# Loading all of the PEER query projection ahead of use into idle SBUF regions, with the sub-keys and the second normalised token block rescheduled to make room

A Trainium2 kernel in raw Bass, reviewed for correctness before it was run.

## The reference

~~~python
import jax, jax.numpy as jnp
from jax import lax
import numpy as np
D_MODEL = 2048
BATCH = 1
SEQ = 256
DEPTH = 1
CHUNK = 64
EPS = 1e-6
GLA_HEADS = 4
GLA_WIDTH = D_MODEL // 2
GLA_DV = GLA_WIDTH // GLA_HEADS
GLA_DK = GLA_DV // 2
GLA_QK = GLA_HEADS * GLA_DK
GLA_GATE_RANK = 16
GLA_TAU = 16.0
MLSTM_HEADS = 4
MLSTM_WIDTH = D_MODEL - GLA_WIDTH
MLSTM_DV = MLSTM_WIDTH // MLSTM_HEADS
MLSTM_DK = MLSTM_DV // 2
MLSTM_QK = MLSTM_HEADS * MLSTM_DK
CONV_WIDTH = 4
IN_SPLITS = (GLA_QK, GLA_QK, GLA_WIDTH, GLA_WIDTH, GLA_GATE_RANK,
             MLSTM_QK, MLSTM_QK, MLSTM_WIDTH, MLSTM_WIDTH, MLSTM_HEADS, MLSTM_HEADS)
IN_COLS = sum(IN_SPLITS)
PEER_HEADS = 8
N_KEYS = 128
N_EXPERTS = N_KEYS * N_KEYS
PEER_QDIM = 256
PEER_TOPK = 16
PEER_BLOCK = 128
PLE_DIM = 256
kernel_name = "hybrid_gla_mlstm_peer_ple"
def rmsnorm(x, g):
    xf = x.astype(jnp.float32)
    y = xf * lax.rsqrt(jnp.mean(xf * xf, axis=-1, keepdims=True) + EPS)
    return (y * g.astype(jnp.float32)).astype(x.dtype)
def head_rmsnorm(h, g, n_heads):
    b, s, w = h.shape
    hh = h.reshape(b, s, n_heads, w // n_heads)
    hh = hh * lax.rsqrt(jnp.mean(hh * hh, axis=-1, keepdims=True) + EPS)
    return hh.reshape(b, s, w) * g.astype(jnp.float32)
def split_cols(proj):
    out, start = [], 0
    for n in IN_SPLITS:
        out.append(proj[..., start:start + n])
        start += n
    return out
def to_chunks(t, n_heads):
    b, s, w = t.shape
    t = t.reshape(b, s // CHUNK, CHUNK, n_heads, w // n_heads)
    return t.transpose(1, 0, 3, 2, 4).astype(jnp.float32)
def from_chunks(t):
    nc, b, h, l, d = t.shape
    return t.transpose(1, 0, 3, 2, 4).reshape(b, nc * l, h * d)
def gates_to_chunks(t):
    b, s, h = t.shape
    return t.reshape(b, s // CHUNK, CHUNK, h).transpose(1, 0, 3, 2).astype(jnp.float32)
def causal_dwconv(x, w, bias):
    out = lax.conv_general_dilated(
        x, w[:, None, :].astype(x.dtype), window_strides=(1,),
        padding=[(CONV_WIDTH - 1, 0)],
        dimension_numbers=('NWC', 'WIO', 'NWC'),
        feature_group_count=x.shape[-1])
    return out + bias.astype(x.dtype)
def gla_chunked(q, k, v, log_a):
    mask = jnp.tril(jnp.ones((CHUNK, CHUNK), dtype=bool))
    nb, nh = q.shape[1], q.shape[2]
    def step(state, inp):
        qc, kc, vc, gc = inp
        b = jnp.cumsum(gc, axis=2)
        diff = b[:, :, :, None, :] - b[:, :, None, :, :]
        decay = jnp.exp(jnp.where(mask[:, :, None], diff, -jnp.inf))
        scores = jnp.sum(qc[:, :, :, None, :] * kc[:, :, None, :, :] * decay, axis=-1)
        o = scores @ vc + jnp.einsum('bhid,bhdv->bhiv', qc * jnp.exp(b), state)
        b_last = b[:, :, -1, :]
        k_dec = kc * jnp.exp(b_last[:, :, None, :] - b)
        state = jnp.exp(b_last)[..., None] * state + jnp.einsum('bhjd,bhjv->bhdv', k_dec, vc)
        return state, o
    s0 = jnp.zeros((nb, nh, GLA_DK, GLA_DV), jnp.float32)
    _, o = lax.scan(step, s0, (q, k, v, log_a))
    return o
def mlstm_chunked(q, k, v, ig, logf):
    mask = jnp.tril(jnp.ones((CHUNK, CHUNK), dtype=bool))
    nb, nh = q.shape[1], q.shape[2]
    def step(carry, inp):
        c_st, n_st, m_st = carry
        qc, kc, vc, ic, fc = inp
        f_cum = jnp.cumsum(fc, axis=-1)
        dmat = jnp.where(mask, f_cum[..., :, None] - f_cum[..., None, :] + ic[..., None, :], -jnp.inf)
        inter = f_cum + m_st[..., None]
        m_row = jnp.maximum(jnp.max(dmat, axis=-1), inter)
        w = jnp.exp(dmat - m_row[..., None])
        s = jnp.einsum('bhid,bhjd->bhij', qc, kc) * w
        w_inter = jnp.exp(inter - m_row)
        num = s @ vc + w_inter[..., None] * jnp.einsum('bhid,bhdv->bhiv', qc, c_st)
        den = jnp.sum(s, axis=-1) + w_inter * jnp.einsum('bhid,bhd->bhi', qc, n_st)
        h = num / jnp.maximum(jnp.abs(den), jnp.exp(-m_row))[..., None]
        f_last = f_cum[..., -1]
        wlog = f_last[..., None] - f_cum + ic
        m_new = jnp.maximum(f_last + m_st, jnp.max(wlog, axis=-1))
        wk = jnp.exp(wlog - m_new[..., None])
        carry_dec = jnp.exp(f_last + m_st - m_new)
        c_st = carry_dec[..., None, None] * c_st + jnp.einsum('bhj,bhjd,bhjv->bhdv', wk, kc, vc)
        n_st = carry_dec[..., None] * n_st + jnp.einsum('bhj,bhjd->bhd', wk, kc)
        return (c_st, n_st, m_new), h
    init = (jnp.zeros((nb, nh, MLSTM_DK, MLSTM_DV), jnp.float32),
            jnp.zeros((nb, nh, MLSTM_DK), jnp.float32),
            jnp.zeros((nb, nh), jnp.float32))
    _, h = lax.scan(step, init, (q, k, v, ig, logf))
    return h
def token_mixers(xn, w_in, gla_gate_up, gla_gate_bias, gla_norm, conv_w, conv_b,
                 igate_bias, fgate_bias, mlstm_norm, w_out):
    gq, gk, gv, gg, glr, mq, mk, mv, mo, mi, mf = split_cols(xn @ w_in)
    log_a = jax.nn.log_sigmoid((glr @ gla_gate_up + gla_gate_bias).astype(jnp.float32)) / GLA_TAU
    o_gla = gla_chunked(to_chunks(gq, GLA_HEADS) * (GLA_DK ** -0.5), to_chunks(gk, GLA_HEADS),
                        to_chunks(gv, GLA_HEADS), to_chunks(log_a, GLA_HEADS))
    y_gla = head_rmsnorm(from_chunks(o_gla), gla_norm, GLA_HEADS) * jax.nn.silu(gg.astype(jnp.float32))
    qk = jax.nn.silu(causal_dwconv(jnp.concatenate([mq, mk], axis=-1), conv_w, conv_b))
    mq_c, mk_c = qk[..., :MLSTM_QK], qk[..., MLSTM_QK:]
    ig = gates_to_chunks(mi + igate_bias)
    logf = jax.nn.log_sigmoid(gates_to_chunks(mf + fgate_bias))
    h = mlstm_chunked(to_chunks(mq_c, MLSTM_HEADS), to_chunks(mk_c, MLSTM_HEADS) * (MLSTM_DK ** -0.5),
                      to_chunks(mv, MLSTM_HEADS), ig, logf)
    y_m = jax.nn.sigmoid(mo.astype(jnp.float32)) * head_rmsnorm(from_chunks(h), mlstm_norm, MLSTM_HEADS)
    y = jnp.concatenate([y_gla, y_m], axis=-1).astype(xn.dtype)
    return y @ w_out
def peer_ffn(xn, w_query, sub_keys, expert_u, expert_v):
    b, s, d = xn.shape
    xt = xn.reshape(-1, PEER_BLOCK, d)
    def block(xb):
        q = (xb @ w_query).reshape(PEER_BLOCK, PEER_HEADS, 2, PEER_QDIM // 2).astype(jnp.float32)
        sc = jnp.einsum('thpd,hpkd->thpk', q, sub_keys.astype(jnp.float32))
        sv, si = lax.top_k(sc, PEER_TOPK)
        cand = (sv[:, :, 0, :, None] + sv[:, :, 1, None, :]).reshape(PEER_BLOCK, PEER_HEADS, PEER_TOPK * PEER_TOPK)
        cidx = (si[:, :, 0, :, None] * N_KEYS + si[:, :, 1, None, :]).reshape(PEER_BLOCK, PEER_HEADS, PEER_TOPK * PEER_TOPK)
        top_s, pos = lax.top_k(cand, PEER_TOPK)
        idx = jnp.take_along_axis(cidx, pos, axis=-1)
        g = jax.nn.softmax(top_s, axis=-1)
        a = jax.nn.gelu(jnp.einsum('thkd,td->thk', expert_u[idx], xb).astype(jnp.float32))
        return jnp.einsum('thk,thkd->td', (g * a).astype(xb.dtype), expert_v[idx])
    return lax.map(block, xt).reshape(b, s, d)
def setup_inputs(seed: int = 0) -> dict:
    key = jax.random.key(seed)
    ks = jax.random.split(key, 24)
    f32 = jnp.float32
    def nrm(k, shape, scale):
        return jax.random.normal(k, shape, f32) * scale
    def gain(k, shape):
        return 1.0 + 0.02 * jax.random.normal(k, shape, f32)
    return {
        "x": nrm(ks[0], (BATCH, SEQ, D_MODEL), 1.0),
        "p": nrm(ks[1], (DEPTH, BATCH, SEQ, PLE_DIM), 1.0),
        "norm_mix": gain(ks[2], (DEPTH, D_MODEL)),
        "w_in": nrm(ks[3], (DEPTH, D_MODEL, IN_COLS), D_MODEL ** -0.5),
        "gla_gate_up": nrm(ks[4], (DEPTH, GLA_GATE_RANK, GLA_QK), GLA_GATE_RANK ** -0.5),
        "gla_gate_bias": nrm(ks[5], (DEPTH, GLA_QK), 0.1),
        "gla_norm": gain(ks[6], (DEPTH, GLA_WIDTH)),
        "mlstm_conv_w": nrm(ks[7], (DEPTH, CONV_WIDTH, 2 * MLSTM_QK), CONV_WIDTH ** -0.5),
        "mlstm_conv_b": nrm(ks[8], (DEPTH, 2 * MLSTM_QK), 0.02),
        "mlstm_igate_bias": nrm(ks[9], (DEPTH, MLSTM_HEADS), 0.1),
        "mlstm_fgate_bias": 3.0 + 3.0 * jax.random.uniform(ks[10], (DEPTH, MLSTM_HEADS), f32),
        "mlstm_norm": gain(ks[11], (DEPTH, MLSTM_WIDTH)),
        "w_out": nrm(ks[12], (DEPTH, GLA_WIDTH + MLSTM_WIDTH, D_MODEL), (GLA_WIDTH + MLSTM_WIDTH) ** -0.5),
        "norm_ffn": gain(ks[13], (DEPTH, D_MODEL)),
        "peer_query": nrm(ks[14], (DEPTH, D_MODEL, PEER_HEADS * PEER_QDIM), D_MODEL ** -0.5),
        "peer_sub_keys": nrm(ks[15], (DEPTH, PEER_HEADS, 2, N_KEYS, PEER_QDIM // 2), (PEER_QDIM // 2) ** -0.5),
        "peer_u": nrm(ks[16], (DEPTH, N_EXPERTS, D_MODEL), D_MODEL ** -0.5),
        "peer_v": nrm(ks[17], (DEPTH, N_EXPERTS, D_MODEL), 0.5),
        "norm_ple": gain(ks[18], (DEPTH, D_MODEL)),
        "w_ple": nrm(ks[19], (DEPTH, PLE_DIM, D_MODEL), PLE_DIM ** -0.5),
        "w_ple_gate": nrm(ks[20], (DEPTH, D_MODEL, D_MODEL), D_MODEL ** -0.5),
        "norm_final": gain(ks[21], (D_MODEL,)),
    }
def reference(x, p, norm_mix, w_in, gla_gate_up, gla_gate_bias, gla_norm, mlstm_conv_w,
              mlstm_conv_b, mlstm_igate_bias, mlstm_fgate_bias, mlstm_norm, w_out, norm_ffn,
              peer_query, peer_sub_keys, peer_u, peer_v, norm_ple, w_ple, w_ple_gate, norm_final):
    h = x
    for i in range(DEPTH):
        h = h + token_mixers(rmsnorm(h, norm_mix[i]), w_in[i], gla_gate_up[i], gla_gate_bias[i],
                             gla_norm[i], mlstm_conv_w[i], mlstm_conv_b[i], mlstm_igate_bias[i],
                             mlstm_fgate_bias[i], mlstm_norm[i], w_out[i])
        h = h + peer_ffn(rmsnorm(h, norm_ffn[i]), peer_query[i], peer_sub_keys[i], peer_u[i], peer_v[i])
        gate = jax.nn.sigmoid(rmsnorm(h, norm_ple[i]) @ w_ple_gate[i])
        h = h + gate * (p[i] @ w_ple[i])
    return rmsnorm(h, norm_final)
_drawn_inputs = setup_inputs
def setup_inputs(seed=0):
    import zlib
    import numpy as np
    out = dict(_drawn_inputs(seed))
    spreads = {}
    factors = {'gla_norm': 24.06,
     'mlstm_conv_b': 3.103,
     'mlstm_igate_bias': 64.0,
     'mlstm_norm': 26.463,
     'norm_ple': 200.0,
     'norm_final': 21.194,
     'norm_ffn': 9.271}
    for name, (base, spread) in spreads.items():
        noise = np.random.default_rng([zlib.crc32(name.encode()), seed]).standard_normal(out[name].shape)
        drawn = base * np.exp(spread * noise) if base else spread * noise
        out[name] = __import__('jax').numpy.asarray(drawn.astype(out[name].dtype))
    for name, factor in factors.items():
        out[name] = (out[name] * factor).astype(out[name].dtype)
    return out
~~~

## The kernel before

This version passed the check below.

Parts that the change does not touch are left out, as marked.

~~~python
from contextlib import ExitStack
import concourse.bass as bass
from concourse import mybir
F32 = mybir.dt.float32
F32R = mybir.dt.float32r
BF16 = mybir.dt.bfloat16
I32 = mybir.dt.int32
U32 = mybir.dt.uint32
U8 = mybir.dt.uint8
ALU = mybir.AluOpType
ACT = mybir.ActivationFunctionType
AXX = mybir.AxisListType.X
P = 128
def build(nc, x, p, norm_mix, w_in, gate_up, gate_bias, gla_norm, conv_w, conv_b, ig_bias, fg_bias,
          mlstm_norm, w_out, norm_ffn, peer_query, sub_keys, peer_u, peer_v, norm_ple, w_ple,
          w_ple_gate, norm_final, out):
    _, S, D = x.shape
    NB = S // P
    KT = D // P
    CW = 512
    NQ = 4
    KQ = KT // NQ
    EPS = 1e-6
    RANK, GQK = gate_up.shape[1:]
    H = 4
    DK = GQK // H
    DV = gla_norm.shape[1] // H
    W2 = H * DV
    TAU = 16.0
    KSC = float(DK) ** -0.5
    CONV = conv_w.shape[1]
    PH, NK = sub_keys.shape[1], sub_keys.shape[3]
    TOPK = 16
    G = NB * PH
    PLE = p.shape[3]
    LEVELS = P.bit_length() - 1
    DEEP = 4
    NEG = -3.0e38
    BIG = 1.0e30
    GLR = 2 * GQK + 2 * W2
    C2 = GLR + RANK
    GATES = C2 + 2 * GQK + 2 * W2
    NSM = RANK + 2 * H
    NA = (GLR + GATES - C2) // CW
    ND = D // CW
    gB, gG = NA, NA + ND
    def slices(w):
        v = w.rearrange("(q k p) n -> q p k n", k=KQ, p=P)
        return [v[q] for q in range(NQ)]
    ctx = ExitStack()
    with ctx:
        KB = 1024
        def at(name, shape, dt, off):
            return nc.alloc_sbuf_tensor_at(name, shape, dt, offset=off)
        base, top = 16512, 229344
# ... lines 56 to 80 left out
        NPAR = 4 * KT + 4 + CONV * 8 + 8
# ... lines 82 to 112 left out
        mixer_end = used[0]
        stack = at("stack", [NPAR, P], F32, off_q)
        wsm = at("wsm", [P, KT, NSM], F32, off_q + 16 * KB)
        wsm_hl = at("wsm_hl", [P, KT, 2 * NSM], F32R, off_q + 18 * KB)
        it_i = at("it_i", [P, P], I32, off_q + 22 * KB)
        it_p = at("it_p", [P, P], I32, off_q + 22 * KB + 512)
        it_x = at("it_x", [P, P], I32, off_q + 23 * KB)
        it_s = at("it_s", [P, P], I32, off_q + 23 * KB + 512)
        it_u = at("it_u", [P, P], F32, off_q + 22 * KB)
        used[0] = scope
        xn2 = next_to("xn2", [P, NB, D], F32)
        off_tq = used[0]
        t_q = next_to("t_q", [P, KT, S], F32)
        wple = at("wple", [P, PLE // P, D], F32, off_tq)
        off_u = used[0]
        u_ring = next_to("u_ring", [P, DEEP, D], F32)
        keys = at("keys", [P, 2 * PH, P], F32, off_u)
        gt = at("gt", [P, 2, NB, CW], F32, off_u)
        ple01 = at("ple01", [P, 2, NB, CW], F32, scope)
        junk_g = [xn2[:, 1, :], u_ring[:, 1, :]]
        hn = u_ring[:, 2:4, :]
        off_qt = used[0]
        qt = next_to("qt", [P, 4, S], F32)
        pin = at("pin", [P, NB, PLE], F32, off_qt)
        pt = at("pt", [P, PLE // P, S], F32, off_qt + 2 * KB)
        ple23 = at("ple23", [P, 2, NB, CW], F32, used[0])
        keyst = next_to("keyst", [P, 2 * PH, P], F32)
        s2 = next_to("s2", [P, 2, NK], F32)
        wk = next_to("wk", [P, 2, NK], F32)
# ... lines 142 to 164 left out
        def pair(name):
            return ctx.enter_context(nc.psum_tensor(name, [P, 2 * CW], F32))
        acc = [pair("acc0"), pair("acc1")]
        mix = [pair("mix0"), pair("mix1")]
        def sem(name):
            return ctx.enter_context(nc.semaphore(name))
        x_in = [sem(f"x_in{b}") for b in range(NB)]
        par_in, wsm_in, gup_in, gb_in = sem("par_in"), sem("wsm_in"), sem("gup_in"), sem("gb_in")
        keys_in, nffn_in, nfin_in, p_in, wple_in = (sem(n) for n in ("keys_in", "nffn_in", "nfin_in", "p_in", "wple_in"))
        raw_in = [sem(f"raw_in{q}") for q in range(NQ)]
        hi_done, lo_done, slice_used = sem("hi_done"), sem("lo_done"), sem("slice_used")
        acc_free = [sem(f"acc_free{i}") for i in range(2)]
        mix_ready = sem("mix_ready")
        mix_free = [sem(f"mix_free{i}") for i in range(2)]
        const_ready, mask_ready = sem("const_ready"), sem("mask_ready")
        tf_ready, thi_done, tlo_done = sem("tf_ready"), sem("thi_done"), sem("tlo_done")
        ssq_ready, var_ready, sqrt_ready = sem("ssq_ready"), sem("var_ready"), sem("sqrt_ready")
        src_ready = sem("src_ready")
        smw_hi, smw_lo, sm_ready, smt_ready = sem("smw_hi"), sem("smw_lo"), sem("sm_ready"), sem("smt_ready")
        abs_ready, softp = sem("abs_ready"), sem("softp")
        diff_ready, decay_ready, qk_ready = sem("diff_ready"), sem("decay_ready"), sem("qk_ready")
        st_ready = sem("st_ready")
        hsq_ready, hvar_ready, hsqrt_ready = sem("hsq_ready"), sem("hvar_ready"), sem("hsqrt_ready")
        tap0_ready, conv_ready, silu_ready, rows_ready = (
            sem(n) for n in ("tap0_ready", "conv_ready", "silu_ready", "rows_ready"))
        out_copied = sem("out_copied")
        expo_ready, wexp_ready = sem("expo_ready"), sem("wexp_ready")
        denr_ready = sem("denr_ready")
        keyst_ready = sem("keyst_ready")
        tq_ready, q_used = sem("tq_ready"), sem("q_used")
        q_ready, qt_ready = sem("q_ready"), sem("qt_ready")
        score_ready, score_taken = sem("score_ready"), sem("score_taken")
        rs_ready = sem("rs_ready")
        xn2_ready, h_ready, h_chunk = sem("xn2_ready"), sem("h_ready"), sem("h_chunk")
        idx_ready, idx_taken, idx_moved = sem("idx_ready"), sem("idx_taken"), sem("idx_moved")
        u_in = [sem(f"u_in{i}") for i in range(DEEP)]
        v_in = [sem(f"v_in{i}") for i in range(DEEP)]
        v_free_dve = sem("v_free_dve")
        u_free, v_free = sem("u_free"), sem("v_free")
        top_ready, gelu_ready, w_ready, diag_ready = sem("top_ready"), sem("gelu_ready"), sem("w_ready"), sem("diag_ready")
        exp_ready = sem("exp_ready")
        peer_ready, peer_taken = sem("peer_ready"), sem("peer_taken")
# ... lines 207 to 215 left out
        M = {n: i for i, n in enumerate(names)}
# ... lines 217 to 230 left out
        def item(phase, i):
            return (i % 2, i // 2) if phase in "AB" else (i // 2, i % 2)
        small_t = y[0:2 * NSM, 0, 0:S]
        def src_blocks(phase):
            return {"A": h, "B": y, "G": h}[phase]
        def part(t, phase, i):
            b, kh = item(phase, i)
            return t[:, kh * 8:kh * 8 + 8, b * P:(b + 1) * P]
        def staged(phase, i):
            return t_q[:, 4 * i:4 * i + 4, :] if phase == "Q" else tfp[:, i % 2, :, :]
        dve_picks = range(DEEP - 1, TOPK, DEEP)
        pe_picks = [k for k in range(TOPK) if k not in dve_picks]
        def free_before(k):
            return DEEP + (G - 1) * TOPK + pe_picks.index(k - DEEP) + 1
        L0 = 11
        PH_NO = {"A": 0, "B": 1, "G": 2}
        EARLY = 6
        def tokens_of(phase):
            return (t_hi_gate, t_lo_gate) if phase == "G" else (t_hi, t_lo)
        def weights_of(s):
            return (w_hi_gate, w_lo_gate) if s >= NQ * gG else (w_hi, w_lo)
        def q_bank(hh):
            return acc[0][:, (hh % 2) * CW:(hh % 2 + 1) * CW]
        def score_bank(hh):
            return acc[1][:, (hh % 2) * CW:(hh % 2 + 1) * CW]
        def qt_of(hh):
            return qt[:, 2 * (hh % 2):2 * (hh % 2) + 2, :]
        with nc.Block() as block:
            @block.sync
            def _(sp):
                for b in range(NB):
                    sp.dma_start(h[:, b, :], x[0, b * P:(b + 1) * P, :]).then_inc(x_in[b], 16)
                sp.wait_ge(par_in, 16 * 8)
                sp.wait_ge(wsm_in, 32)
                def stream(w, g0, n, col0):
                    quarter = slices(w)
                    def chunk(g, col):
                        for q in range(NQ):
                            if not (isinstance(g, int) and g == 0):
                                sp.wait_ge(lo_done, g * NQ + q - NQ + 1)
                            sp.dma_start(raw[:, q, :, :], quarter[q][:, :, col]).then_inc(raw_in[q], 16)
                    first = 1 if g0 == 0 else 0
                    if first:
                        chunk(0, slice(col0, col0 + CW))
                    with sp.Fori(first, n) as c:
                        chunk(c + g0, bass.ds(c * CW + col0, CW))
                stream(w_in[0], 0, 2, 0)
                stream(w_in[0], 2, 2, C2)
                stream(w_in[0], 4, 2, 2 * GQK)
                stream(w_in[0], 6, 2, C2 + 2 * GQK)
                stream(w_in[0], 8, 2, 2 * GQK + W2)
                stream(w_in[0], 10, 2, C2 + 2 * GQK + W2)
                stream(w_out[0], gB, ND, 0)
                def query_slice_used(c, q):
                    if q == NQ - 1:
                        sp.wait_ge(q_ready, 2 * c + 2)
                    else:
                        sp.wait_ge(q_used, c * (NQ - 1) + q + 1)
                quarter = slices(peer_query[0])
                for c in range(ND):
                    for q in range(NQ):
                        if c == 0:
                            sp.wait_ge(lo_done, (gG - 1) * NQ + q + 1)
                        else:
                            query_slice_used(c - 1, q)
                        sp.dma_start(raw[:, q, :, :], quarter[q][:, :, c * CW:(c + 1) * CW]).then_inc(raw_in[q], 16)
                quarter = slices(w_ple_gate[0])
                for q in range(NQ):
                    if q == NQ // 2:
                        sp.wait_ge(v_in[DEEP - 1], 16 * (TOPK // DEEP) * G)
                    query_slice_used(ND - 1, q)
                    sp.dma_start(raw[:, q, :, :], quarter[q][:, :, 0:CW]).then_inc(raw_in[q], 16)
                sp.wait_ge(xn2_ready, NB)
                sp.dma_start(nrow[:, :], norm_final.partition_broadcast(P)).then_inc(nfin_in, 16)
                stream(w_ple_gate[0], gG + 1, ND - 1, CW)
                for b in range(NB):
                    sp.wait_ge(out_ready[b], 1)
                    sp.dma_start(out[0, b * P:(b + 1) * P, :], hn[:, b, :]).then_inc(out_done, 16)
                sp.wait_ge(out_done, 16 * NB)
            @block.gpsimd
            def _(pool):
                nc.gpsimd.memset(ident[:, :], 0.0)
                pool.drain()
                nc.gpsimd.affine_select(out=ident[:, :], in_=ident[:, :], compare_op=ALU.not_equal, fill=1.0,
                                        base=0, pattern=[[-1, P]], channel_multiplier=1)
                nc.gpsimd.iota(it_i[:, :], pattern=[[1, P]], base=0, channel_multiplier=0)
                nc.gpsimd.iota(it_p[:, :], pattern=[[0, P]], base=0, channel_multiplier=1)
                nc.gpsimd.memset(cbias[:, :], 0.0)
                nc.gpsimd.memset(sel[:, :, :], 0.0)
# ... lines 320 to 325 left out
                nc.gpsimd.affine_select(out=sel[:, :, :], in_=sel[:, :, :], compare_op=ALU.not_equal, fill=1.0,
                                        base=0, pattern=[[-1, H], [0, P]], channel_multiplier=1)
                pool.drain().then_inc(const_ready, 1)
                pool.wait_ge(tlo_done, 8)
                pool.dma_start(keys[:, :, :], sub_keys[0].rearrange("h t k d -> k (h t) d")).then_inc(keys_in, 16)
                pool.dma_start(nrow[:, :], norm_ffn[0].partition_broadcast(P)).then_inc(nffn_in, 16)
                nc.gpsimd.iota(ti[:, 0, :], pattern=[[1, TOPK]], base=0, channel_multiplier=0)
                pool.drain()
# ... lines 334 to 338 left out
                def step(g, e, up, down, lead=0, last=False):
                    if down:
                        pool.wait_ge(idx_taken, g)
                        tock(0)
                        nc.gpsimd.tensor_copy(idxv[:, e, :], idxu[:, 1 - e, :]).then_inc(idx_moved, 1)
                    if up:
                        pool.wait_ge(idx_ready, g + 1)
                        tock(1)
                        nc.gpsimd.tensor_copy(idxu[:, e, :], idxn[:, :]).then_inc(idx_taken, 1)
                        pool.wait_ge(idx_taken, g + 1)
                        tock(2)
                    if down:
                        pool.wait_ge(idx_moved, g)
                        tock(3)
                    if lead:
                        pool.dma_start(wple[:, :, :], w_ple[0].rearrange("(k p) n -> p k n", p=P)).then_inc(wple_in, 16)
                    for i in range(TOPK + lead):
                        if up and i < TOPK:
                            k = i
                            pool.wait_ge(u_free, g * TOPK + k + 1)
                            nc.gpsimd.tensor_tensor(tick[:, 2 * k:2 * k + 1], tick[:, 2 * TOPK + 4:2 * TOPK + 5], tick[:, 2 * TOPK + 5:2 * TOPK + 6], ALU.add)
                            nc.gpsimd.indirect_dma_start(
                                u_ring[:, k % DEEP, :], None, u_rows,
                                bass.IndirectOffsetOnAxis(idxu[:, e, k:k + 1], 0)).then_inc(u_in[k % DEEP], 16)
                        if down and i >= lead:
                            k = i - lead
                            if not last or k < DEEP:
                                pool.wait_ge(v_free, (g - 1) * TOPK + k + 1)
                            elif k in dve_picks:
                                pool.wait_ge(v_free_dve, k // DEEP)
                            else:
                                pool.wait_ge(v_free, free_before(k))
                            nc.gpsimd.tensor_tensor(tick[:, 2 * k + 1:2 * k + 2], tick[:, 2 * TOPK + 4:2 * TOPK + 5], tick[:, 2 * TOPK + 5:2 * TOPK + 6], ALU.add)
                            nc.gpsimd.indirect_dma_start(
                                v_ring[:, k % DEEP, :], None, v_rows,
                                bass.IndirectOffsetOnAxis(idxv[:, e, k:k + 1], 0)).then_inc(v_in[k % DEEP], 16)
                nc.gpsimd.memset(tick[:, :], 0.0)
                pool.drain()
                step(0, 0, True, False)
                step(1, 1, True, True)
                with pool.Fori(2, G - 2, 2) as g:
                    step(g, 0, True, True)
                    step(g + 1, 1, True, True)
                pool.dma_start(pin[:, :, :], p[0, 0].rearrange("(b q) n -> q b n", q=P)).then_inc(p_in, 16)
                step(G - 2, 0, True, True)
                step(G - 1, 1, True, True, lead=2)
                step(G, 0, False, True, last=True)
            @block.scalar
            def _(act):
                def rms_square(src, junk, phase_no, b):
                    act.activation(junk, src, ACT.Square, accum_out=stat[:, 2 * phase_no + b:2 * phase_no + b + 1]).then_inc(ssq_ready, 1)
                def rms_sqrt(n, lo, hi):
                    act.wait_ge(var_ready, n)
                    act.activation(stat[:, 16 + lo:16 + hi], stat[:, 8 + lo:8 + hi], ACT.Sqrt).then_inc(sqrt_ready, 1)
                def t_hi_part(phase, items=range(4)):
                    no = PH_NO[phase]
                    for i in items:
                        act.wait_ge(tf_ready, 4 * no + i + 1)
                        act.activation(part(tokens_of(phase)[0], phase, i), staged(phase, i), ACT.Copy).then_inc(thi_done, 1)
                def split_hi(s):
                    g, q = s // NQ, s % NQ
                    act.wait_ge(raw_in[q], 16 * (g + 1 + (ND if g >= gG else 0)))
                    if s >= 2:
                        act.wait_ge(slice_used, s - 1)
                    act.activation(weights_of(s)[0][:, s % 2, :, :], raw[:, q, :, :], ACT.Copy).then_inc(hi_done, 1)
                def copy_out(g, dst, func, scale=1.0):
                    act.wait_ge(slice_used, NQ * (g + 1))
                    act.activation(dst, acc_view(g), func, scale=scale).then_inc(acc_free[g % 2], 1)
                def acc_view(g):
                    if g < 4:
                        return acc[g % 2][:, :].rearrange("p (s t) -> p s t", t=S)
                    return acc[g % 2][:, :].rearrange("p (b n) -> p b n", n=CW)
                def rows(dst0, vec, n):
                    act.dma_start(stack[dst0:dst0 + n, :], vec).then_inc(par_in, 16)
# ... lines 413 to 512 left out
                for g in range(NA):
                    for q in range(NQ):
                        if g * NQ + q >= 2:
                            split_hi(g * NQ + q)
                        if q == 1 and g >= 1:
                            put_out(g - 1)
                        act_slot(g * NQ + q)
                split_hi(NQ * gB)
                put_out(NA - 1)
                split_hi(NQ * gB + 1)
                t_hi_part("B", (2, 3))
                for s in range(NQ * gB + 2, NQ * gG):
                    split_hi(s)
                act.wait_ge(h_ready, NB)
                for b in range(NB):
                    rms_square(h[:, b, :], xn2[:, b, :], 1, b)
                rms_sqrt(3, 2, 4)
                def take_query(hh):
                    act.wait_ge(q_ready, hh + 1)
                    if hh >= 2:
                        act.wait_ge(score_ready, hh - 1)
                    act.activation(qt_of(hh), q_bank(hh).rearrange("p (a t) -> p a t", t=S), ACT.Copy).then_inc(qt_ready, 1)
                def softmax_top(g):
                    act.wait_ge(top_ready, g + 1)
                    act.activation(ex[:, :], topc[:, :], ACT.Exp, bias=esm[:, 0:1], accum_out=esm[:, 1:2]).then_inc(exp_ready, 1)
                def gelu_of(g):
                    act.wait_ge(u_free, DEEP + TOPK * (g + 1))
                    act.activation(act_a[:, :], dots[:, :], ACT.Gelu_apprx_tanh).then_inc(gelu_ready, 1)
                def diags(g, picks=range(TOPK)):
                    if picks[0] == 0:
                        act.wait_ge(w_ready, g + 1)
                    for k in picks:
                        act.wait_ge(v_free, g * TOPK + k + 1)
                        act.activation(diag[:, k % DEEP, :], ident[:, :], ACT.Copy, scale=wgt[:, k:k + 1]).then_inc(diag_ready, 1)
                def take_ple(c):
                    wait_mix(act, f"pl{c}")
# ... lines 549 to 571 left out
                take_ple(ND - 1)
                act.drain().then_inc(ple_ready, ND)
                act.wait_ge(w_ready, G)
                for k in pe_picks:
                    act.wait_ge(v_free, (G - 1) * TOPK + k + 1 if k < DEEP else free_before(k))
                    act.activation(diag[:, k % DEEP, :], ident[:, :], ACT.Copy, scale=wgt[:, k:k + 1]).then_inc(diag_ready, 1)
                split_hi(NQ * gG)
                split_hi(NQ * gG + 1)
# ... lines 580 to 583 left out
                def gate(c):
                    if c >= 2:
                        act.wait_ge(h_ready, 2 * NB + c - 1)
                    act.wait_ge(slice_used, NQ * (gG + c + 1))
                    for b in range(NB):
                        ins = act.activation(gt[:, c % 2, b, :], acc_view(gG + c)[:, b, :], ACT.Sigmoid, scale=stat[:, 20 + b:21 + b])
                    ins.then_inc(acc_free[(gG + c) % 2], 1)
                    act.drain().then_inc(gate_ready, 1)
                for g in range(gG, gG + ND):
                    for q in range(NQ):
# ... lines 594 to 603 left out
                        if q == 1 and g > gG:
                            gate(g - gG - 1)
                act.wait_ge(h_ready, 2 * NB + ND - 1)
                for b in range(NB):
                    act.activation(junk_g[b][:, 0:3 * CW], h[:, b, 0:3 * CW], ACT.Square, accum_out=stat[:, 24 + b:25 + b]).then_inc(ssq_ready, 1)
                act.wait_ge(slice_used, NQ * (gG + ND))
                for b in range(NB):
                    act.activation(gt[:, (ND - 1) % 2, b, :], acc_view(gG + ND - 1)[:, b, :], ACT.Sigmoid,
                                   scale=stat[:, 20 + b:21 + b]).then_inc(gate_last, 1)
                for b in range(NB):
                    act.wait_ge(h_ready, 2 * NB + ND + b)
                    act.activation(junk_g[b][:, 3 * CW:], h[:, b, 3 * CW:], ACT.Square, accum_out=stat[:, 6 + b:7 + b]).then_inc(ssq_ready, 1)
                rms_sqrt(5, 6, 8)
# ... lines 617 to 619 left out
            def _(dve):
                V = nc.vector
# ... lines 622 to 649 left out
                def t_lo_part(phase, i):
                    dve.wait_ge(thi_done, 4 * PH_NO[phase] + i + 1)
                    hi, lo = tokens_of(phase)
                    V.tensor_tensor(part(lo, phase, i), staged(phase, i), part(hi, phase, i).bitcast(F32),
                                    ALU.subtract).then_inc(tlo_done, 1)
                def split_lo(s):
                    q = s % NQ
                    dve.wait_ge(hi_done, s + 1)
                    if s >= 2:
                        dve.wait_ge(slice_used, s - 1)
                    hi, lo = weights_of(s)
                    V.tensor_tensor(lo[:, s % 2, :, :], raw[:, q, :, :], hi[:, s % 2, :, :].bitcast(F32),
                                    ALU.subtract).then_inc(lo_done, 1)
                dve.wait_ge(const_ready, 1)
                dve.drain().then_inc(u_free, DEEP)
                dve.drain().then_inc(v_free, DEEP)
                wait_mix(dve, "par")
                V.tensor_copy(par[:, :], mix_of("par")[:, 0:NPAR]).then_inc(free_sem("par"), 1)
# ... lines 668 to 889 left out
                def add_chunk(c):
                    g = gB + c
                    dve.wait_ge(slice_used, NQ * (g + 1))
                    hv = h[:, :, c * CW:(c + 1) * CW]
                    V.tensor_tensor(hv, hv, acc[g % 2][:, :].rearrange("p (b n) -> p b n", n=CW), ALU.add).then_inc(acc_free[g % 2], 1)
# ... lines 895 to 898 left out
                for g in range(gB, gG):
                    for q in range(NQ):
# ... lines 901 to 909 left out
                        if (c, q) == (2, 2):
                            take_keys(1)
                            dve.drain().then_inc(keyst_ready, 1)
                        if (c, q) == (ND - 1, 3):
                            t_scale("Q", pF, 2)
# ... lines 915 to 917 left out
                def take_scores(hh):
                    dve.wait_ge(score_ready, hh + 1)
                    for b in range(NB):
                        ins = V.tensor_scalar(sc[:, b * PH + hh, :], score_bank(hh)[:, b * 2 * NK:(b + 1) * 2 * NK],
                                              stat[:, 18 + b:19 + b], None, ALU.mult)
                    ins.then_inc(score_taken, 1)
                STAGES = 12
# ... lines 925 to 980 left out
                def products(g, b, picks=range(TOPK), select=None):
                    for k in picks:
                        dve.wait_ge(u_in[k % DEEP], 16 * (TOPK // DEEP) * g + 16 * (k // DEEP + 1))
                        V.tensor_tensor_reduce(out=u_ring[:, k % DEEP, :], in0=u_ring[:, k % DEEP, :], in1=xn2[:, b, :],
                                               scale=1.0, scalar=0.0, op0=ALU.mult, op1=ALU.add,
# ... lines 986 to 994 left out
                dve.wait_ge(const_ready, 2)
                def normed(b):
                    V.scalar_tensor_tensor(xn2[:, b, :], h[:, b, :], stat[:, 18 + b:19 + b], nrow[:, :],
                                           ALU.mult, ALU.mult).then_inc(xn2_ready, 1)
                rms_scale(3, 4, 2, 4)
                dve.wait_ge(nffn_in, 16)
                normed(0)
                take_scores(0)
                dve.drain()
                top_k(0)
                dve.drain()
                current_top(0)
                normed(1)
                products(0, 0, range(0, 5))
                take_scores(1)
                for k in range(5, 11):
                    products(0, 0, (k,))
                    top_k_stage(1, 2 * (k - 5))
                    top_k_stage(1, 2 * (k - 5) + 1)
                products(0, 0, range(11, 13))
                take_scores(2)
                products(0, 0, range(13, 15))
                take_scores(3)
                products(0, 0, range(15, TOPK))
                weights(0)
# ... lines 1020 to 1023 left out
                    dve.drain().then_inc(src_ready, 1)
                def one_group(g, b, more=()):
                    dve.drain()
                    current_top(g)
                    products(g, b, select=g + 1)
                    for hh in more:
                        take_scores(hh)
                    weights(g)
                one_group(1, 0, (4, 5))
                for hh in range(EARLY, PH):
                    one_group(hh - EARLY + 2, 0, (hh,))
                for b in range(NB):
                    with dve.Fori(max(b * PH, PH - EARLY + 2), (b + 1) * PH - 2 * (b == NB - 1)) as g:
                        one_group(g, b)
                dve.drain()
                current_top(G - 2)
                add_half(0, mix, 0)
                add_half(0, mix, 1)
                dve.drain().then_inc(h_ready, 1)
                dve.drain().then_inc(peer_taken, 1)
                products(G - 2, NB - 1, select=G - 1)
                weights(G - 2)
                dve.drain()
                current_top(G - 1)
                wait_mix(dve, "pt")
# ... lines 1049 to 1052 left out
                def add_row(k):
                    dve.wait_ge(v_in[k % DEEP], 16 * (TOPK // DEEP) * (G - 1) + 16 * (k // DEEP + 1))
                    V.scalar_tensor_tensor(h[:, 1, :], v_ring[:, k % DEEP, :], wgt[:, k:k + 1], h[:, 1, :],
                                           ALU.mult, ALU.add).then_inc(v_free_dve, 1)
                    dve.drain()
# ... lines 1058 to 1115 left out
            def _(pe):
                T = nc.tensor
# ... lines 1118 to 1135 left out
                def token_slice(set_no, s_slot, q, lo_count, blocks=range(NB)):
                    t_hi, t_lo = tokens_of("G" if lo_count > NQ * gG else "B")
                    w_hi, w_lo = weights_of(lo_count - 1)
                    pe.wait_ge(lo_done, lo_count)
                    for k in range(KQ):
                        kt = q * KQ + k
# ... lines 1142 to 1146 left out
                    if blocks[-1] == NB - 1:
                        ins.then_inc(slice_used, 1)
                def column_slice(set_no, s_slot, q, lo_count):
                    pe.wait_ge(lo_done, lo_count)
                    for k in range(KQ):
                        kt = q * KQ + k
                        for c in range(CW // P):
                            for n, (w, a) in enumerate(((w_hi, t_hi), (w_hi, t_lo), (w_lo, t_hi))):
                                ins = T.matmul(acc[set_no][:, c * S:(c + 1) * S], w[:, s_slot, k, c * P:(c + 1) * P], a[:, kt, :],
                                               start=(kt == 0 and n == 0 and c % 2 == 0), stop=(kt == KT - 1 and n == 2),
                                               skip_group_check=True)
                    ins.then_inc(slice_used, 1)
                def chunk(g, kind, after=None):
                    begin_chunk(g % 2, g // 2 if g >= 2 else None)
# ... lines 1161 to 1167 left out
                transposes("A")
                pe.wait_ge(tlo_done, 2)
                def small_products():
                    take_mix(pe, "sm")
# ... lines 1172 to 1204 left out
                def pe_slot(s):
                    if s == 1:
                        pe.wait_ge(tlo_done, 4)
                        small_products()
                    if s == 3:
# ... lines 1210 to 1272 left out
                for g in range(NA):
                    chunk(g, column_slice if g < 4 else token_slice, pe_slot)
                pe.wait_ge(tlo_done, 6)
                def transpose_h(c):
                    pe.wait_ge(h_chunk, c + 1)
# ... lines 1278 to 1283 left out
                def after_b(s):
# ... lines 1285 to 1287 left out
                    if r == 1:
                        pe.wait_ge(tlo_done, 8)
                    if r in (5, 9, 13):
                        transpose_h(r // 4 - 1)
                    if r == 7:
                        for i in range(2):
                            take_mix(pe, f"key{i}")
                            pe.wait_ge(keys_in, 16)
                            for k in range(8):
                                ins = T.transpose(mix_of(f"key{i}")[:, k * P:(k + 1) * P], keys[:, i * 8 + k, :], ident[:, :])
                            ins.then_inc(mix_ready, 1)
                for g in range(gB, gG):
                    chunk(g, token_slice, after_b)
                def query(hh, kts):
                    c = hh // 2
                    for kt in kts:
                        q, k = kt // KQ, kt % KQ
                        if kt == 0:
                            pe.wait_ge(acc_free[0], gG // 2)
                            if hh >= 2:
                                pe.wait_ge(qt_ready, hh - 1)
                        if k == 0:
                            pe.wait_ge(raw_in[q], 16 * (gG + c + 1))
                            if hh == 0:
                                pe.wait_ge(tq_ready, q + 1)
                        for a in range(2):
                            n0 = (hh % 2) * 2 * P + a * P
                            ins = T.matmul(q_bank(hh)[:, a * S:(a + 1) * S], raw[:, q, k, n0:n0 + P], t_q[:, kt, :],
                                           start=(kt == 0 and a == 0), stop=(kt == KT - 1), skip_group_check=True)
                        if kt == KT - 1:
                            ins.then_inc(q_ready, 1)
                        elif k == KQ - 1 and hh % 2 == 1:
                            ins.then_inc(q_used, 1)
                def scores(hh):
                    pe.wait_ge(keyst_ready, 1)
                    pe.wait_ge(qt_ready, hh + 1)
                    if hh == 0:
                        pe.wait_ge(acc_free[1], gG // 2)
                    if hh >= 2:
                        pe.wait_ge(score_taken, hh - 1)
                    for b in range(NB):
                        for a in range(2):
                            ins = T.matmul(score_bank(hh)[:, (b * 2 + a) * P:(b * 2 + a + 1) * P], qt_of(hh)[:, a, b * P:(b + 1) * P],
                                           keyst[:, hh * 2 + a, :], start=True, stop=True)
                    ins.then_inc(score_ready, 1)
                query(0, range(0, KQ))
                transpose_h(ND - 1)
                query(0, range(KQ, KT))
                scores(0)
                for hh in range(1, EARLY):
                    query(hh, range(0, KQ))
                    if hh > 1:
                        scores(hh - 1)
                    query(hh, range(KQ, KT))
                scores(EARLY - 1)
                for b, pairs in enumerate((mix, acc)):
                    if b == 1:
                        pe.wait_ge(score_taken, PH)
                    if b == 0:
                        for i in range(2):
# ... lines 1348 to 1352 left out
                    def down(g, picks, last=False, between=None):
                        for k in picks:
                            pe.wait_ge(diag_ready, g * TOPK + (pe_picks.index(k) if last else k) + 1)
                            pe.wait_ge(v_in[k % DEEP], 16 * (TOPK // DEEP) * g + 16 * (k // DEEP + 1))
                            for j in range(4):
                                ins = T.matmul(pairs[j // 2][:, (j % 2) * CW:(j % 2 + 1) * CW], diag[:, k % DEEP, :],
# ... lines 1359 to 1399 left out
                for q in range(2):
                    pe.wait_ge(tlo_done, 9)
                    pe.wait_ge(src_ready, 2 * NB + 3)
                    token_slice(gG % 2, q, q, gG * NQ + q + 1, blocks=(0,))
                    transposes("G", (2 + q,))
                pe.wait_ge(tlo_done, 11)
                for q in range(2):
                    token_slice(gG % 2, q, q, gG * NQ + q + 1, blocks=(1,))
                pe.wait_ge(tlo_done, 12)
                for q in range(2, NQ):
                    token_slice(gG % 2, q % 2, q, gG * NQ + q + 1)
# ... lines 1411 to 1417 left out
_INS = ['x', 'p', 'norm_mix', 'w_in', 'gla_gate_up', 'gla_gate_bias', 'gla_norm', 'mlstm_conv_w', 'mlstm_conv_b',
        'mlstm_igate_bias', 'mlstm_fgate_bias', 'mlstm_norm', 'w_out', 'norm_ffn', 'peer_query', 'peer_sub_keys',
        'peer_u', 'peer_v', 'norm_ple', 'w_ple', 'w_ple_gate', 'norm_final']
def kernel(**inputs):
# ... lines 1422 to 1427 left out
    for name in _INS:
        a = _np.ascontiguousarray(inputs[name])
        arrays[f"in_{name}_dram"] = a
        args.append(nc.dram_tensor(f"in_{name}_dram", a.shape, _mybir.dt.from_np(a.dtype), kind="ExternalInput").ap())
    shape = tuple(inputs['x'].shape)
    args.append(nc.dram_tensor("out_0_dram", shape, _mybir.dt.float32, kind="ExternalOutput").ap())
# ... lines 1434 to 1437 left out
~~~

## The change

The four 512-column chunks of `peer_query` no longer stream one after another through `raw`. Chunk 0 is loaded into the idle `u_ring` while `w_out` is still streaming, chunk 1 into the weight-split area, chunk 2 into `raw`, and chunk 3 into pieces of the token area, the second half of `xn2` and one `raw` slot. The query matmuls should then find their weights already on chip. To free the space, the sub-keys move to the first half of `xn2`, the normalisation of token block 1 is delayed until all queries are done, and the expert gathers wait for the query reads of the slots they overwrite.

~~~diff
--- before.py
+++ after.py
@@ -125,9 +125,13 @@
         t_q = next_to("t_q", [P, KT, S], F32)
         wple = at("wple", [P, PLE // P, D], F32, off_tq)
         off_u = used[0]
         u_ring = next_to("u_ring", [P, DEEP, D], F32)
-        keys = at("keys", [P, 2 * PH, P], F32, off_u)
+        keys = at("keys", [P, 2 * PH, P], F32, scope)
+        qw_u = at("qw_u", [P, NQ, KQ, CW], F32, off_u)
+        qw_v = at("qw_v", [P, NQ, KQ, CW], F32, off_w)
+        qw_t = at("qw_t", [P, 2, KQ, CW], F32, base + 32 * KB)
+        qw_x = at("qw_x", [P, KQ, CW], F32, scope + 8 * KB)
         gt = at("gt", [P, 2, NB, CW], F32, off_u)
         ple01 = at("ple01", [P, 2, NB, CW], F32, scope)
         junk_g = [xn2[:, 1, :], u_ring[:, 1, :]]
         hn = u_ring[:, 2:4, :]
@@ -190,9 +194,12 @@
         out_copied = sem("out_copied")
         expo_ready, wexp_ready = sem("expo_ready"), sem("wexp_ready")
         denr_ready = sem("denr_ready")
         keyst_ready = sem("keyst_ready")
-        tq_ready, q_used = sem("tq_ready"), sem("q_used")
+        tq_ready = sem("tq_ready")
+        q_in = [sem(f"q_in{c}") for c in range(ND)]
+        q_rest = sem("q_rest")
+        u_slot_read = sem("u_slot_read")
         q_ready, qt_ready = sem("q_ready"), sem("qt_ready")
         score_ready, score_taken = sem("score_ready"), sem("score_taken")
         rs_ready = sem("rs_ready")
         xn2_ready, h_ready, h_chunk = sem("xn2_ready"), sem("h_ready"), sem("h_chunk")
@@ -248,8 +255,12 @@
         def tokens_of(phase):
             return (t_hi_gate, t_lo_gate) if phase == "G" else (t_hi, t_lo)
         def weights_of(s):
             return (w_hi_gate, w_lo_gate) if s >= NQ * gG else (w_hi, w_lo)
+        def query_slice(c, q):
+            if c == ND - 1:
+                return (qw_t[:, 0], qw_t[:, 1], qw_x[:, :, :], raw[:, 0])[q]
+            return (qw_u, qw_v, raw)[c][:, q, :, :]
         def q_bank(hh):
             return acc[0][:, (hh % 2) * CW:(hh % 2 + 1) * CW]
         def score_bank(hh):
             return acc[1][:, (hh % 2) * CW:(hh % 2 + 1) * CW]
@@ -279,27 +290,32 @@
                 stream(w_in[0], 4, 2, 2 * GQK)
                 stream(w_in[0], 6, 2, C2 + 2 * GQK)
                 stream(w_in[0], 8, 2, 2 * GQK + W2)
                 stream(w_in[0], 10, 2, C2 + 2 * GQK + W2)
-                stream(w_out[0], gB, ND, 0)
-                def query_slice_used(c, q):
-                    if q == NQ - 1:
-                        sp.wait_ge(q_ready, 2 * c + 2)
-                    else:
-                        sp.wait_ge(q_used, c * (NQ - 1) + q + 1)
-                quarter = slices(peer_query[0])
-                for c in range(ND):
-                    for q in range(NQ):
-                        if c == 0:
-                            sp.wait_ge(lo_done, (gG - 1) * NQ + q + 1)
-                        else:
-                            query_slice_used(c - 1, q)
-                        sp.dma_start(raw[:, q, :, :], quarter[q][:, :, c * CW:(c + 1) * CW]).then_inc(raw_in[q], 16)
+                quarters = slices(peer_query[0])
+                def query_load(c, q, done):
+                    sp.dma_start(query_slice(c, q), quarters[q][:, :, c * CW:(c + 1) * CW]).then_inc(done, 16)
+                stream(w_out[0], gB, 2, 0)
+                sp.wait_ge(tlo_done, 8)
+                for q in range(NQ):
+                    query_load(0, q, q_in[0])
+                stream(w_out[0], gB + 2, 2, 2 * CW)
+                for q in range(NQ):
+                    sp.wait_ge(lo_done, (gG - 1) * NQ + q + 1)
+                    query_load(2, q, q_in[2])
+                sp.wait_ge(slice_used, NQ * gG)
+                for q in range(NQ):
+                    query_load(1, q, q_in[1])
+                sp.wait_ge(keyst_ready, 1)
+                for q in range(NQ - 1):
+                    query_load(3, q, q_in[3])
+                sp.wait_ge(q_ready, 6)
+                query_load(3, NQ - 1, q_rest)
                 quarter = slices(w_ple_gate[0])
                 for q in range(NQ):
                     if q == NQ // 2:
                         sp.wait_ge(v_in[DEEP - 1], 16 * (TOPK // DEEP) * G)
-                    query_slice_used(ND - 1, q)
+                    sp.wait_ge(q_ready, PH)
                     sp.dma_start(raw[:, q, :, :], quarter[q][:, :, 0:CW]).then_inc(raw_in[q], 16)
                 sp.wait_ge(xn2_ready, NB)
                 sp.dma_start(nrow[:, :], norm_final.partition_broadcast(P)).then_inc(nfin_in, 16)
                 stream(w_ple_gate[0], gG + 1, ND - 1, CW)
@@ -349,13 +365,20 @@
                         tock(2)
                     if down:
                         pool.wait_ge(idx_moved, g)
                         tock(3)
+                        if isinstance(g, int) and g == 1:
+                            pool.wait_ge(q_ready, 4)
                     if lead:
                         pool.dma_start(wple[:, :, :], w_ple[0].rearrange("(k p) n -> p k n", p=P)).then_inc(wple_in, 16)
                     for i in range(TOPK + lead):
                         if up and i < TOPK:
                             k = i
+                            if isinstance(g, int) and g == 0 and k < DEEP:
+                                if k == DEEP - 1:
+                                    pool.wait_ge(q_ready, 2)
+                                else:
+                                    pool.wait_ge(u_slot_read, k + 1)
                             pool.wait_ge(u_free, g * TOPK + k + 1)
                             nc.gpsimd.tensor_tensor(tick[:, 2 * k:2 * k + 1], tick[:, 2 * TOPK + 4:2 * TOPK + 5], tick[:, 2 * TOPK + 5:2 * TOPK + 6], ALU.add)
                             nc.gpsimd.indirect_dma_start(
                                 u_ring[:, k % DEEP, :], None, u_rows,
@@ -396,9 +419,9 @@
                         act.wait_ge(tf_ready, 4 * no + i + 1)
                         act.activation(part(tokens_of(phase)[0], phase, i), staged(phase, i), ACT.Copy).then_inc(thi_done, 1)
                 def split_hi(s):
                     g, q = s // NQ, s % NQ
-                    act.wait_ge(raw_in[q], 16 * (g + 1 + (ND if g >= gG else 0)))
+                    act.wait_ge(raw_in[q], 16 * (g + 1))
                     if s >= 2:
                         act.wait_ge(slice_used, s - 1)
                     act.activation(weights_of(s)[0][:, s % 2, :, :], raw[:, q, :, :], ACT.Copy).then_inc(hi_done, 1)
                 def copy_out(g, dst, func, scale=1.0):
@@ -524,9 +547,10 @@
                 for s in range(NQ * gB + 2, NQ * gG):
                     split_hi(s)
                 act.wait_ge(h_ready, NB)
                 for b in range(NB):
-                    rms_square(h[:, b, :], xn2[:, b, :], 1, b)
+                    act.drain()
+                    rms_square(h[:, b, :], xn2[:, 0, :], 1, b)
                 rms_sqrt(3, 2, 4)
                 def take_query(hh):
                     act.wait_ge(q_ready, hh + 1)
                     if hh >= 2:
@@ -1003,9 +1027,8 @@
                 dve.drain()
                 top_k(0)
                 dve.drain()
                 current_top(0)
-                normed(1)
                 products(0, 0, range(0, 5))
                 take_scores(1)
                 for k in range(5, 11):
                     products(0, 0, (k,))
@@ -1032,8 +1055,12 @@
                 one_group(1, 0, (4, 5))
                 for hh in range(EARLY, PH):
                     one_group(hh - EARLY + 2, 0, (hh,))
                 for b in range(NB):
+                    if b == NB - 1:
+                        dve.wait_ge(score_ready, PH)
+                        normed(NB - 1)
+                        dve.drain()
                     with dve.Fori(max(b * PH, PH - EARLY + 2), (b + 1) * PH - 2 * (b == NB - 1)) as g:
                         one_group(g, b)
                 dve.drain()
                 current_top(G - 2)
@@ -1306,19 +1333,22 @@
                             pe.wait_ge(acc_free[0], gG // 2)
                             if hh >= 2:
                                 pe.wait_ge(qt_ready, hh - 1)
                         if k == 0:
-                            pe.wait_ge(raw_in[q], 16 * (gG + c + 1))
+                            if kt == 0:
+                                pe.wait_ge(q_in[c], 16 * (NQ - (c == ND - 1)))
+                            if c == ND - 1 and q == NQ - 1:
+                                pe.wait_ge(q_rest, 16)
                             if hh == 0:
                                 pe.wait_ge(tq_ready, q + 1)
                         for a in range(2):
                             n0 = (hh % 2) * 2 * P + a * P
-                            ins = T.matmul(q_bank(hh)[:, a * S:(a + 1) * S], raw[:, q, k, n0:n0 + P], t_q[:, kt, :],
+                            ins = T.matmul(q_bank(hh)[:, a * S:(a + 1) * S], query_slice(c, q)[:, k, n0:n0 + P], t_q[:, kt, :],
                                            start=(kt == 0 and a == 0), stop=(kt == KT - 1), skip_group_check=True)
                         if kt == KT - 1:
                             ins.then_inc(q_ready, 1)
-                        elif k == KQ - 1 and hh % 2 == 1:
-                            ins.then_inc(q_used, 1)
+                        elif k == KQ - 1 and hh == 1:
+                            ins.then_inc(u_slot_read, 1)
                 def scores(hh):
                     pe.wait_ge(keyst_ready, 1)
                     pe.wait_ge(qt_ready, hh + 1)
                     if hh == 0:
~~~

## The check

The check is the build for the chip, then a run in the instruction-level simulator with its race detector on. The run must end, and the outputs must be finite and agree with the reference within bounds. The ways it can end:

A. it passes
B. a data race: two accesses to the same memory (SBUF, PSUM or DRAM) that nothing orders, a PSUM bank conflict among them
C. a semaphore race: a wait that different increments can meet, or an increment or clear that is not ordered with a wait and can change what the wait sees
D. deadlock or hang: instructions wait on each other for ever, whether the build finds the cycle, the simulator stops, or the run times out
E. NaN or inf turns up in an output or on the way
F. wrong values: finite, but they differ from the reference by more than the check allows
G. a read of memory that was never written or still holds another tile's data, or an access out of bounds
H. the build refuses the kernel: no space, an operand or instruction that the hardware rules do not allow, or a check of the builder such as low-precision accumulation
I. the chip stops the program with an error

## The review, before the run

**Region sizes.** `u_ring` is 4·2048·4 = 32 KB and `qw_u` is 4·4·512·4 = 32 KB, so slot k is exactly `qw_u[:, k]`. `keys` takes 16·128·4 = 8 KB at `scope`, which is `xn2[:, 0]`. `qw_x` takes the 8 KB of `xn2[:, 1]`.

**`u_ring` reuse.** SP loads chunk 0 after `sp.wait_ge(tlo_done, 8)`. That wait comes after the last B token split, hence after all mixer work on DVE, ACT and PE. Head 1 raises `u_slot_read` at kt 3, 7 and 11, which is three increments. Pool waits for 1, 2, 3 on slots 0 to 2 and for `q_ready` 2 on slot 3. The counts match, and head 0 has read each slot earlier in PE order.

**Weight area and v gathers.** `qw_v` is written after `slice_used >= NQ * gG`, so every B matmul has read its weights. The first v gather is in `step(1, ...)`, after `pool.wait_ge(q_ready, 4)`; that covers heads 2 and 3, the readers of chunk 1.

**`raw`.** Chunk 2 waits on the last `lo_done` of each slot. The slot-0 reload for chunk 3 waits on `q_ready` 6, after heads 4 and 5. The gate weights wait on `q_ready` 8. Query loads no longer raise `raw_in`, and `split_hi` accordingly drops its `ND` term: gate chunk g is the (g+1)th load on each `raw_in[q]`.

**DMA semaphores.** `q_in[0..2]` receive 64 and are waited at 64. `q_in[3]` receives 48 and is waited at 48. `q_rest` receives 16 and is waited at 16. Each wait needs the full sum, so no partial completion can satisfy it.

**`w_out` split.** The second call uses `gB + 2` and `2 * CW`, with the loop restarting at c = 0. Chunk numbers and columns therefore stay correct.

**`xn2[:, 0]`.** PE reads `keys`, DVE copies them out, and `h_ready` follows on DVE. ACT's junk squares come after that wait. Both squares now share one output, and `act.drain()` separates them. `normed(0)` waits through `sqrt_ready`.

**`xn2[:, 1]`.** `normed(NB - 1)` now waits on `score_ready` 8, which follows query 7 in PE order. Its first readers are groups 8 and up, after a drain. Groups 1 to 7 use block 0, and `select=g + 1` reads only scores. `nrow` stays valid because SP reloads it only after `xn2_ready` reaches 2. The visible writes to `h[:, 1]` come later.

**Deadlock.** Group 0 gathers need `q_ready` 2, which needs `scores(0)` and `take_query(0)` but no DVE score copy. `q_ready` 4 needs `scores(2)`, hence `score_taken` 1, and DVE gives that before its first product. `q_ready` 6 needs `score_taken` 3, which DVE reaches with group 0 gathers alone. The `score_ready` 8 wait is already met, because DVE took score 7 in group 3. SP meets `tlo_done` 8 early: PE slot 1 of B already waits for it.

**Indices and numerics.** `query_slice(3, q)` gives [P, 4, 512] in all four cases, the shape of the DMA source. The matmul operands, dtypes and summation order are unchanged.

**Least trust.** `qw_t` sits at the literal `base + 32 * KB`, and the base layout is not shown. The name suggests the B token area, dead after `slice_used >= NQ * gG`. If `v_ring`, `h` or the score buffer reached there, this would be a race: the v gathers wait only for `q_ready` 4 while `qw_t` is read until 8. `v_ring` most likely lies at `off_w`, and the separate gate weight buffers fit that reading. Gate weights placed over the token area would be ordered by `raw_in`, which follows `q_ready` 8. The early use of the whole `u_ring` and of `xn2[:, 0]` is the second doubt, but `tlo_done` 8 closes all mixer work.

Chances: A 0.74, B 0.11, C 0.02, D 0.04, E 0.01, F 0.04, G 0.02, H 0.02, I 0.00.

Forecast: A

## The result

The version passed the check. It also gave the right result on a Trainium2 chip.

## An earlier try

An earlier version of this change failed with a data race:

~~~text
RaceCondition: Single-core race (core 0)
WRITE(qw_x_108) without proper synchronization with prior op WRITE(xn2_100) which is Activation instruction #156, but this WRITE is only synchronized with Activation instructions through #154. The current op is SDMA packets on HWDGE queue of SP (qSPDynamicHW) engines 0,1,2,3,4,5,6,7,8,9,10,11,12,13,14,15 (#80 on engine 0).
Prior Instruction I-2071 : ACT Activation out=[dt.float32@xn2_100_set+2048:[[4096, 128], [1, 2048]], dt.float32@stat_69_set+3:[[64, 128], [1, 1]]] in=[dt.float32@h_49_set+2048:[[4096, 128], [1, 2048]], 0, 1, 0] func=ActivationFunctionType.Square  update:S[ssq_ready]++1
Current Instruction I-485 :  SP DMACopy out=[dt.float32@qw_x_108_set:[[2048, 128], [512, 4], [1, 512]]] in=[dt.float32@in_peer_query_dram_set+2098688:[[2048, 128], [262144, 4], [1, 512]]] queue=qSPDynamicHW mode=Copy oob_is_err=True cce_op=AluOpType.bypass single_packet=False ant_dge_precooked=True  update:S[q_in3]+=16
~~~

From that version to this one:

~~~diff
--- before.py
+++ after.py
@@ -542,19 +542,20 @@
                         act_slot(g * NQ + q)
                 split_hi(NQ * gB)
                 put_out(NA - 1)
                 split_hi(NQ * gB + 1)
                 t_hi_part("B", (2, 3))
                 for s in range(NQ * gB + 2, NQ * gG):
                     split_hi(s)
                 act.wait_ge(h_ready, NB)
                 for b in range(NB):
-                    rms_square(h[:, b, :], xn2[:, b, :], 1, b)
+                    act.drain()
+                    rms_square(h[:, b, :], xn2[:, 0, :], 1, b)
                 rms_sqrt(3, 2, 4)
                 def take_query(hh):
                     act.wait_ge(q_ready, hh + 1)
                     if hh >= 2:
                         act.wait_ge(score_ready, hh - 1)
                     act.activation(qt_of(hh), q_bank(hh).rearrange("p (a t) -> p a t", t=S), ACT.Copy).then_inc(qt_ready, 1)
                 def softmax_top(g):
                     act.wait_ge(top_ready, g + 1)
                     act.activation(ex[:, :], topc[:, :], ACT.Exp, bias=esm[:, 0:1], accum_out=esm[:, 1:2]).then_inc(exp_ready, 1)
~~~

## Why

**Second half of `xn2`.** This is the place the earlier try decides. There ACT wrote its junk squares with `rms_square(h[:, b, :], xn2[:, b, :], 1, b)`.

The tool named the ACT write at `xn2_100_set+2048` with statistic `+3`. Since 2·1 + 1 = 3, that is the square of block 1. The DMA read from offset 2098688 = 1024·2048 + 1536, which is quarter 2 of column chunk 3, loaded into `qw_x`. `qw_x` lies at `scope + 8 * KB`, the bytes of `xn2[:, 1]`.

SP issues that load after `sp.wait_ge(slice_used, NQ * gG)` and `sp.wait_ge(keyst_ready, 1)`. Neither follows ACT's squares. This version sends both squares to `xn2[:, 0, :]`, so the conflicting write is gone, and `act.drain()` separates the two squares.

**First half of `xn2`.** `keys` now lies there. PE transposes it, DVE takes the result and raises `keyst_ready`, and DVE's later work leads to `h_ready`. ACT squares only after `act.wait_ge(h_ready, NB)`. `normed(0)` follows `rms_scale(3, 4, 2, 4)`, after the square root.

**Delayed block 1.** `normed(NB - 1)` overwrites `qw_x`. It runs after `dve.wait_ge(score_ready, PH)`, and head 7's scores follow its query through `qt_ready`. DVE has already waited for this count in `take_scores(7)`, in group 3. Left in its old place in group 0, the write would have had only `score_ready` 1 before it, with heads 6 and 7 still to read `qw_x` (not run).

**Chunk 0 and the u gathers.** One quarter is 4·512 = 2048 elements, exactly one `u_ring` slot. Head 1 raises `u_slot_read` at the end of quarters 0, 1 and 2, and quarter 3 raises `q_ready` to 2. Pool waits for 1, 2, 3 and then `q_ready` 2. Signalling on head 0 would have let a gather overwrite weights that head 1 still reads (not run).

**Counts on `raw_in`.** Here gG = 16. Query loads no longer raise `raw_in`, so gate chunk 16 is the 17th load of each slot, and `16 * (g + 1)` is 272. With the old `ND` term ACT would wait for 336, while SP's next gate load waits on that chunk's `lo_done`. That would hang (not run).

**DMA sums.** `q_in[0]` to `q_in[2]` get 64, `q_in[3]` gets 48 and `q_rest` gets 16. Each wait asks for the whole sum of its semaphore. The late `raw[:, 0]` load has its own semaphore, so its partial increments cannot fill the count of the first three loads. The Trainium skill's page "DMA: Bandwidth & Descriptors" describes that hazard for DMAs in flight on one semaphore.

**Progress.** `q_ready` 4, awaited in `step(1, 1, True, True)`, needs `scores(2)` and so `score_taken` 1. DVE gives that before its first product. `q_ready` 6 needs `score_taken` 3, which DVE reaches with group 0 gathers alone.

**Not settled.** The layout behind `base`, `off_w` and `v_ring` is left out. The clean run shows no unordered access to `qw_t` or `qw_v`, but not which line orders each one. No run has the shared square output without `act.drain()`, and none drops the `keyst_ready` wait or the `score_ready` 8 wait, so their need is not shown. No timing is shown either.

## On a chip

The version also gave the right result on a Trainium2 chip, so nothing shown remains open about its values there. How many chip runs were made is not shown, so the result says nothing about rare timings; the ordering rests on the waits in the code and the race detector's clean run.

## The review in hindsight

The forecast was right. The deciding step was going region by region and counting: three `u_slot_read` increments plus `q_ready` 2 for the four slots, 64, 48 and 16 on the query semaphores, and 16·(g+1) on `raw_in`.

There is one real gap, at the place that decided the earlier try. The review says "Both squares now share one output, and `act.drain()` separates them" but does not say why the output had to move. Its paragraph on `xn2[:, 1]` lists only later writers and readers; it never asks who wrote those bytes before the `qw_x` load. The diff line replacing `xn2[:, b, :]` by `xn2[:, 0, :]`, set beside SP's waits on `slice_used` and `keyst_ready`, shows that the old square was unordered against that DMA.

Least trust went to `qw_t` and then to the early use of `u_ring` and `xn2[:, 0]`. The layout was left out, so that doubt was fair, but the one race shown lay in the other half of `xn2`.

## What to carry to other kernels

When a buffer is lent to a prefetch, list every earlier writer and reader of its bytes as well as the later ones, including scratch outputs whose values nobody reads: a discarded square was enough for a data race here. For each earlier one, find what orders the load after that access, such as a wait on the loading engine; for each later one, find what orders it after the load or the load's last reader, such as its own wait. When loads move to other semaphores, recount the old ones, and let waits on DMA semaphores ask for the full sum of all loads that may by then have been issued on that semaphore.
